# A change to a kernel

A Trainium2 kernel in raw Bass. Each change is traced through the code before it is run; then its result is given, and at the end why.

## The inputs

From the reference program:

~~~python
D_MODEL = 2048
BATCH = 1
SEQ = 128
DEPTH = 2
DEC_BATCH = 1
DEC_SEQ = 512
PAST_LEN = 128
GRID_W = 64
EPS = 1e-6
CHUNK = 64
Q_BLOCK = 128
H_A = 4
DK_A = 128
DV_A = 128
W_A = H_A * DV_A
CONV_K = 5
H_B = 8
Q_LORA = 512
KV_LORA = 256
NOPE_DIM = 128
ROPE_DIM = 64
AXIS_ROPE = ROPE_DIM // 2
DV_B = 128
W_B = H_B * DV_B
ROPE_THETA = 10000.0
SM_SCALE = (NOPE_DIM + ROPE_DIM) ** -0.5
H_C = 4
DK_C = 128
DV_C = 128
W_C = H_C * DV_C
MIX_W = W_A + W_B + W_C
SPLIT_SIZES = (H_A * DK_A, H_A * DK_A, W_A, W_A, 2 * H_A, 2 * H_A,
               Q_LORA, KV_LORA, ROPE_DIM, W_B,
               H_C * DK_C, H_C * DK_C, W_C, W_C, W_C, 2 * H_C, 2 * H_C)
N_IN = sum(SPLIT_SIZES)
kernel_name = 'hybrid_gdn_mla_mlstm_diffusion_step'
~~~

The reference program's inputs, by name, type and shape:

~~~text
x_prompt: float32 [1, 128, 2048]
x_sample: float32 [1, 512, 2048]
cache_mla_ckv: float32 [1, 2, 128, 256]
cache_mla_krope: float32 [1, 2, 128, 64]
state_gdn: float32 [1, 2, 2, 4, 128, 128]
state_mlstm_c: float32 [1, 2, 2, 4, 128, 128]
state_mlstm_n: float32 [1, 2, 2, 4, 128]
state_mlstm_m: float32 [1, 2, 2, 4]
c: float32 [1, 2048]
c_ctx: float32 [2048]
w_ada: float32 [2, 2048, 6144]
b_ada: float32 [2, 6144]
g_pre: float32 [2, 2048]
g_post: float32 [2, 2048]
w_in: float32 [2, 2048, 6496]
gdn_conv: float32 [2, 5, 1536]
gdn_a_log: float32 [2, 2, 4]
gdn_dt_bias: float32 [2, 2, 4]
gdn_norm: float32 [2, 128]
mla_q_norm: float32 [2, 512]
mla_kv_norm: float32 [2, 256]
mla_w_uq: float32 [2, 512, 1536]
mla_w_ukv: float32 [2, 256, 2048]
mlstm_b_i: float32 [2, 2, 4]
mlstm_b_f: float32 [2, 2, 4]
mlstm_norm: float32 [2, 128]
w_out: float32 [2, 2048, 2048]
~~~

## The kernel

This version passes the check below. Parts that the changes do not touch are left out, as marked.

~~~python
import math
from contextlib import ExitStack
import numpy as np
import concourse.bass as bass
from concourse import mybir
F32 = mybir.dt.float32
F32R = mybir.dt.float32r
F16 = mybir.dt.float16
ACT = mybir.ActivationFunctionType
ALU = mybir.AluOpType
AX = mybir.AxisListType.X
P = 128
DEPTH, D_MODEL, CTX, LAT = 2, 2048, 128, 512
TOK = CTX + LAT
TILES = TOK // P
HALF = TOK // 2
KT = D_MODEL // P
H_A, H_B, H_C = 4, 8, 4
Q_TILES, KV_TILES = 4, 2
PAST = 128
KEYS = TOK + PAST
EPS = 1e-6
CONV_K = 5
PADW = TOK + 8
CONVW = TOK + 4
SM_SCALE = float((128 + 64) ** -0.5)
DK_SCALE = float(P ** -0.5)
NEG = -1.0e30
LEVELS = 7
GATE_COLS = 104
ADA_HALVES = 2 * 3 * KT
STREAM = dict(gates=2, gdn=8 * H_A, mlstm=10 * H_C, mla_in=30, mla=2 * H_B, out=2 * KT)
STREAM_HALVES = sum(STREAM.values())
CELLS = 8
RAW_SLOTS = 4
C_ID, C_ONE, C_NEG, C_FOLD, C_ROPE = 0, 128, 256, 512, 640
# ... lines 37 to 43 left out
PRM_WIDTH = _at
class Stage:
    def __init__(self, name, sems, passed, book):
        self.name, self.sems, self.passed = name, sems, passed
        self.book = book.setdefault(name, {e: {} for e in sems})
        self.total = {e: self.book[e].get("", 1) for e in sems}
    def body(self, me, eng, turn):
        return Body(self, me, eng, turn)
class Body:
    def __init__(self, stage, me, eng, turn):
        self.stage, self.me, self.eng, self.n = stage, me, eng, 0
        self.base = {e: 0 if turn is None else eng.snap(turn * stage.total[e]) for e in stage.sems}
        self.seen = {}
    def value(self, who, n):
        return self.base[who] + n
    def did(self, ins, label=None):
        ins.then_inc(self.stage.sems[self.me], 1)
        self.n += 1
        if label:
            self.stage.book[self.me][label] = self.n
        return ins
    def link(self, ins, label=None):
        self.did(ins, label)
        self.eng.wait_ge(self.stage.sems[self.me], self.value(self.me, self.n))
    def wait(self, who, label):
        n = self.stage.book[who].get(label, 1)
        if self.seen.get(who, 0) < n:
            self.seen[who] = n
            self.eng.wait_ge(self.stage.sems[who], self.value(who, n))
    def end(self):
        self.stage.book[self.me][""] = self.n
        for who in self.stage.sems:
            n = self.n if who == self.me else self.stage.total[who]
            self.eng.wait_ge(self.stage.sems[who], self.value(who, n))
        self.eng.sem_inc(self.stage.passed, 1)
def build(nc, io, book):
    ctx = ExitStack()
    with ctx:
# ... lines 82 to 87 left out
        def stage(name, engines="pe act dve"):
            return Stage(name, {e: sem(f"{name}_{e}_steps") for e in engines.split()}, sem(f"{name}_passed"), book)
        h_hi = sb("h_hi", [P, KT, TOK], F32R)
        h_lo = sb("h_lo", [P, KT, TOK], F32R)
        xo = sb("xo", [P, KT, TOK])
        raw = sb("raw", [P, RAW_SLOTS, CELLS, P])
        w_hi = sb("w_hi", [P, 2, CELLS, P], F32R)
        w_lo = sb("w_lo", [P, 2, CELLS, P], F32R)
        W = sb("work", [P, 17, TOK])
        con = sb("constants", [P, C_WIDTH])
        lvl = sb("level_masks", [P, 2, LEVELS, P], F16)
        prm = sb("parameters", [P, PRM_WIDTH])
# ... lines 100 to 104 left out
        colt = sb("column_temps", [P, 12, TILES])
        hcw = sb("head_conv", [P, 3, CONV_K])
# ... lines 107 to 112 left out
        cst = sb("small_constants", [P, 3])
        pj = [ps(f"projection{i}", [P, 2, 512]) for i in range(2)]
        wa = ps("wa", [P, 1024])
        wb = ps("wb", [P, 1024])
        rows = nc.dram_tensor("rows", [5, 8, TOK], F32, kind="Internal").ap()
        x_kept = nc.dram_tensor("x_kept", [P, KT, TOK], F32, kind="Internal").ap()
        ident = con[:, C_ID:C_ID + P]
# ... lines 120 to 122 left out
        def tiled(ap):
            return ap.rearrange("p (t c) -> p t c", c=P)
        def over_tiles(ap):
            return ap.unsqueeze(1).to_broadcast([P, TILES, P])
        def over_cols(ap):
            return ap.unsqueeze(2).to_broadcast([P, TILES, P])
        def halves(ap):
# ... lines 130 to 139 stand in the diff
        split_part = sem("split_part")
        split_used = sem("split_used")
# ... lines 142 to 144 left out
        x_saved = sem("x_saved")
# ... lines 146 to 149 left out
        rows_in = [sem(f"rows_in{d}") for d in range(2)]
# ... lines 151 to 159 left out
        s_ada = stage("ada", "pe dve")
# ... lines 161 to 166 stand in the diff
        s_spl = stage("out_split", "dve pe")
# ... lines 168 to 171 left out
        def _(sp):
            sp.dma_start(con[:, :], io["constants"]).then_inc(const_in, 16)
            sp.dma_start(lvl[:, :, :, :], io["levels"]).then_inc(const_in, 16)
            sp.dma_start(cond_t[:, :, :], io["cond"]).then_inc(const_in, 16)
            sp.dma_start(xo[:, :, :], io["x"]).then_inc(x_in, 16)
# ... lines 177 to 189 left out
        def _(pool):
# ... lines 191 to 210 left out
        def _(pe):
            mm = nc.tensor.matmul
            def parts_ready(n):
                pe.wait_ge(split_done, n + 1)
            def project(out, n):
                last = None
                for half in range(2):
                    parts_ready(n + half)
                    for c in range(CELLS):
                        k = half * CELLS + c
                        for a in range(2):
                            hs = slice(a * HALF, (a + 1) * HALF)
                            o = out[:, a, 0:HALF]
                            mm(o, w_hi[:, half, c, :], h_hi[:, k, hs], start=(k == 0), stop=False)
                            mm(o, w_hi[:, half, c, :], h_lo[:, k, hs], start=False, stop=False)
                            last = mm(o, w_lo[:, half, c, :], h_hi[:, k, hs], start=False, stop=(k == KT - 1))
                    if half == 0:
                        last.then_inc(split_used, 1)
                return last
            def used_and(B, last, n, label):
# ... lines 231 to 236 stand in the diff
                    last = mm(T(out, t), T(lhs, t), T(rhs, t), start=True, stop=True)
                return last
            def transposed(out, src):
                last = None
                for t in range(TILES):
                    last = nc.tensor.transpose(T(out, t), T(src, t), ident)
                return last
            def column_sums(out, src, first=True, last=True):
                mm(out[:, 0:512], ones, src[:, 0:512], start=first, stop=last)
                return mm(out[:, 512:TOK], ones, src[:, 512:TOK], start=first, stop=last)
            pe.wait_ge(const_in, 48)
            with pe.Fori(0, DEPTH) as l:
# ... lines 249 to 269 left out
                B.end()
# ... lines 271 to 276 stand in the diff
                        B.did(pe.nop())
# ... lines 278 to 280 left out
                    B.did(last, f"columns{n}")
# ... lines 282 to 310 stand in the diff
                                B.wait("act", f"ld taken{d}{v}")
# ... lines 312 to 317 stand in the diff
                        B.wait("act", f"wT taken{d}")
                        B.wait("dve", f"kdec{d}")
                        order = [0, 1, 2, 3, 4] if d == 0 else [0, 4, 3, 2, 1]
                        for n, t in enumerate(order):
                            st = state[:, min(n, 1), 0:P]
                            last = mm(wa[:, 0:P], T(wt(11), t), T(wt(14), t), start=True, stop=(n == 0))
                            if n == 1:
                                pe.wait_ge(state_in[d], (l * H_A + h + 1) * 16)
# ... lines 326 to 332 left out
                            B.wait("act", f"vnew taken{d}{n}")
# ... lines 334 to 361 stand in the diff
                            if n:
# ... lines 363 to 368 left out
                            if n:
                                mm(wa[:, 512:512 + P], state[:, 1, P:2 * P], T(wt(10), t), start=True, stop=False)
# ... lines 371 to 384 stand in the diff
                    B.wait("act", f"cq squared{k}")
                    B.did(column_sums(wa, wt(10 + k), k == 0, k == Q_TILES - 1), f"cq sum{k}")
                for k in range(KV_TILES):
                    B.wait("act", f"ckv squared{k}")
# ... lines 389 to 394 left out
                with pe.Fori(0, H_B) as h:
                    B = s_mla.body("pe", pe, l * H_B + h)
                    n0_ = pe.snap(l * STREAM_HALVES + h * 2
# ... lines 398 to 406 left out
                    for which in range(2):
                        for k in range(Q_TILES):
                            for a in range(2):
                                hs = slice(a * HALF, (a + 1) * HALF)
# ... lines 411 to 456 left out
                with pe.Fori(0, KT // 2) as f:
                    B = s_out.body("pe", pe, l * (KT // 2) + f)
                    n0_ = pe.snap(l * STREAM_HALVES + f * 4 + (STREAM_HALVES - STREAM["out"]))
# ... lines 460 to 467 left out
        @block.scalar
# ... lines 469 to 474 stand in the diff
            act.wait_ge(const_in, 48)
# ... lines 476 to 479 left out
            with act.Fori(0, DEPTH) as l:
                act.dma_start(prm[:, :], io["params"][l, :, :]).then_inc(params_in, 16)
                act.dma_start(m0[:, :], io["m0"][l, :, :]).then_inc(m0_in, 16)
                act.wait_ge(x_in, 16)
                act.dma_start(x_kept, xo[:, :, :]).then_inc(x_saved, 16)
# ... lines 485 to 497 left out
                B.wait("pe", "gates")
# ... lines 499 to 504 left out
                B.link(A(W[0:8, 1, :], W[0:8, 1, :], ACT.Copy, scale=-1.0), "x")
# ... lines 506 to 511 stand in the diff
                B.link(A(W[0:8, 8:10, :], W[0:8, 8:10, :], ACT.Exp, scale=-1.0), "em exp")
                for d in range(2):
                    hs = slice(4 * d, 4 * d + 4)
                    act.dma_start(rows[0, hs, :], W[hs, 10 + 2 * d, :]).then_inc(rows_out, 16)
                    act.dma_start(rows[1, hs, :], W[hs, 14, :]).then_inc(rows_out, 16)
                    act.dma_start(rows[2, hs, :], W[hs, 2 + d, :]).then_inc(rows_out, 16)
# ... lines 518 to 523 stand in the diff
                B.did(act.nop())
                B.end()
                with act.Fori(0, H_A) as h:
# ... lines 527 to 560 stand in the diff
                        B.did(A(wt(7), wt(7), ACT.Exp), f"decay{d}")
                        for v in range(1, LEVELS):
                            B.wait("pe", f"ld{d}{v}")
# ... lines 564 to 574 stand in the diff
                            B.did(A(T(wt(9), t), wa[:, 0:P], ACT.Copy), f"vnew taken{d}{n}")
# ... lines 576 to 595 stand in the diff
                    for d in range(1):
                        act.dma_start(state[:, 1, 0:P], io["state_c"][l, d, h, :, :]).then_inc(cstate_in[d], 16)
                        act.dma_start(n0[:, :], io["state_n"][l, d, h, :, :]).then_inc(cstate_in[d], 16)
# ... lines 599 to 621 stand in the diff
                        if d == 0:
                            B.wait("dve", "hB ready")
                            act.dma_start(state[:, 1, 0:P], io["state_c"][l, 1, h, :, :]).then_inc(cstate_in[1], 16)
                            act.dma_start(n0[:, :], io["state_n"][l, 1, h, :, :]).then_inc(cstate_in[1], 16)
# ... lines 626 to 631 stand in the diff
                    rsqrt(B, wt(7), wa[:, 0:TOK], wt(7), 1.0 / P, "h rstd")
                    for d in range(2):
                        act.wait_ge(cstate_out[d], (l * H_C + h + 1) * 32)
# ... lines 635 to 637 left out
                act.dma_start(flat(15, 2 * P), io["cache_ckv"][l, :, :]).then_inc(cache_in, 16)
# ... lines 639 to 653 stand in the diff
                B.wait("dve", "cache split")
# ... lines 655 to 658 left out
                B.wait("pe", f"cq sum{Q_TILES - 1}")
                rsqrt(B, wt(10), wa[:, 0:TOK], wt(10), 1.0 / (Q_TILES * P), "cq rstd", mid="cq logged")
                B.wait("pe", f"ckv sum{KV_TILES - 1}")
# ... lines 662 to 664 left out
                B.wait("dve", "ckv normed")
# ... lines 666 to 702 left out
        def _(dve):
            V = nc.vector
            tt, ts, stt = V.tensor_tensor, V.tensor_scalar, V.scalar_tensor_tensor
            def sigmoid_from_exp(B, ap, label=None):
                B.link(ts(ap, ap, 1.0, None, ALU.add))
                B.link(V.reciprocal(ap, ap), label)
# ... lines 709 to 716 left out
            with dve.Fori(0, DEPTH) as l:
# ... lines 718 to 788 left out
                for d, M in ((0, MF), (1, MB)):
                    B.did(tt(W[0:8, 8 + d, :], M, W[0:8, 11 + 2 * d, :], ALU.add), "em")
# ... lines 791 to 851 stand in the diff
                        B.did(tt(tiled(wt(15)), tiled(wt(2)), over_cols(colt[:, 3, :]), ALU.mult), f"kbg{d}")
# ... lines 853 to 860 stand in the diff
                            if n == 0:
# ... lines 862 to 869 left out
                                B.link(tt(T(wt(4), t), T(wt(4), t), wa[:, 512:512 + P], ALU.add), f"o taken{d}{n}")
# ... lines 871 to 882 stand in the diff
                    B.wait("pe", "v turned")
                    B.did(V.tensor_copy(wt(4), wb[:, 0:TOK]), "v turned taken")
                    for d in range(2):
                        last_at = P - 1 if d == 0 else 0
                        dve.wait_ge(crows_in[d], (l * H_C + h + 1) * 48)
                        dve.wait_ge(cstate_in[d], (l * H_C + h + 1) * 32)
                        B.did(ts(state[:, 1, P:2 * P], ones, n0[:, 0:1], None, ALU.mult), f"n rep{d}")
                        B.link(ts(colt[:, 0, :], tokc[:, 3 + d, :, bass.ds(h + 4 * d, 1)].rearrange("p t o -> p (t o)"), 1.0, None, ALU.mult))
                        B.did(tt(colt[:, 4, :].unsqueeze(2), colt[:, 0, :].unsqueeze(2),
                                 tiled(wt(5))[:, :, last_at:last_at + 1], ALU.subtract))
                        B.link(tt(tiled(wt(8)), over_cols(colt[:, 0, :]), tiled(wt(5)), ALU.subtract))
                        B.link(tt(tiled(wt(8)), tiled(wt(8)), over_tiles(neg(d)), ALU.add), f"gap{d}")
                        B.did(tt(wt(10), wt(0), wt(6), ALU.mult))
                        B.wait("act", f"wk col{d}")
                        B.did(tt(tiled(wt(11)), tiled(wt(3)), over_cols(colt[:, 5, :]), ALU.mult))
                        B.wait("pe", f"qk{d}")
# ... lines 899 to 916 left out
                                B.link(tt(T(wt(12), t), T(wt(12), t), q, ALU.add))
# ... lines 918 to 928 stand in the diff
# ... lines 929 to 931 left out
# ... lines 932 to 939 stand in the diff
# ... lines 940 to 945 left out
                B.wait("act", "cq rstd")
# ... lines 947 to 950 left out
                B.wait("act", "ckv rstd")
# ... lines 952 to 1000 left out
    depth, rows_, _ = w.shape
# ... lines 1002 to 1006 left out
    depth, rows_, _ = w.shape
# ... lines 1008 to 1012 left out
    at = np.arange(64)
# ... lines 1014 to 1023 left out
    at = np.arange(LAT)
# ... lines 1025 to 1030 left out
    lvl = np.zeros((P, 2, LEVELS, P), np.float32)
# ... lines 1032 to 1045 left out
    con, lvl = constants()
    L = DEPTH
    def cols(a, n):
        return a.reshape(L, n, P).transpose(0, 2, 1)
    at = np.cumsum([0, 512, 512, 512, 512, 8, 8, 512, 256, 64, 1024, 512, 512, 512, 512, 512, 8, 8])
    qa, ka, va, za, ga, ba, cq, ckv, kr, zb, qc, kc, vc, oc, zc, ic, fc = at[:17]
    def tile(first, n=0):
        return first + n * P + np.arange(P)
    gates = np.full(P, -1)
# ... lines 1055 to 1096 left out
    for _ in range(2):
# ... lines 1098 to 1109 left out
~~~

## The check

Each version is built for the chip and then run in the instruction-level simulator with its race detector on. The run must end, and the outputs must be finite and agree with the reference within bounds. A version can fail by a data race, a semaphore race, a deadlock, NaN or inf, wrong values, a read of memory that it has not written, or a refusal by the build. The simulator fills memory that was never written with NaN and refuses most reads of bytes that still belong to an earlier tile.

## Change 1, to the kernel above

~~~diff
--- before.py
+++ after.py
@@ -130,10 +130,16 @@
             return ap.rearrange("p (a n) -> p a n", a=2)
         def wt(i):
             return W[:, i, :]
+        def xt(i):
+            return xo[:, i, :]
+        lvt = [wt(12), xt(9)]
+        row_g, row_beta = [wt(5), xt(10)], [wt(6), xt(11)]
         def T(ap, t):
             return ap[:, t * P:(t + 1) * P]
-        def flat(i, n):
-            return W[:, i:i + 2, :].rearrange("p a n -> p (a n)")[:, 0:n]
+        def flat(i, n, of=W):
+            return of[:, i:i + 2, :].rearrange("p a n -> p (a n)")[:, 0:n]
+        pads = [flat(9, PADW), flat(11, PADW), flat(13, PADW)]
+        convs = [flat(15, CONVW), flat(10, CONVW, xo), flat(7, CONVW)]
         raw_full = [sem(f"raw_full{s}") for s in range(RAW_SLOTS)]
         raw_free = [sem(f"raw_free{s}") for s in range(RAW_SLOTS)]
         split_done = sem("split_done")
@@ -161,6 +167,7 @@
         s_norm = stage("norm")
         s_gate = stage("gates")
         s_gdn = stage("gdn")
+        s_mli = stage("mlstm_in", "pe act")
         s_mls = stage("mlstm")
         s_min = stage("mla_in")
         s_mla = stage("mla")
@@ -231,6 +238,38 @@
                 last.then_inc(split_used, 1)
                 pe.wait_ge(split_used, n + 2)
                 B.did(pe.nop(), label)
+            class Ahead:
+                def __init__(self, B, n, tiles):
+                    self.B, self.n, self.tiles, self.at, self.unsaid = B, n, tiles, 0, None
+                def say(self):
+                    if self.unsaid is not None:
+                        pe.wait_ge(split_used, self.n + (2 * self.unsaid + 4))
+                        self.B.did(pe.nop(), f"ahead{self.unsaid}")
+                        self.unsaid = None
+                def cells(self, count):
+                    for _ in range(count):
+                        j, k = divmod(self.at, KT)
+                        if j == self.tiles:
+                            break
+                        self.say()
+                        if k == 0 and j >= 2:
+                            self.B.wait("act", f"ahead taken{j - 2}")
+                        half, c = divmod(k, CELLS)
+                        if c == 0:
+                            parts_ready(self.n + (2 * j + half))
+                        for a in range(2):
+                            hs, o = slice(a * HALF, (a + 1) * HALF), pj[j % 2][:, a, 0:HALF]
+                            mm(o, w_hi[:, half, c, :], h_hi[:, k, hs], start=(k == 0), stop=False)
+                            mm(o, w_hi[:, half, c, :], h_lo[:, k, hs], start=False, stop=False)
+                            last = mm(o, w_lo[:, half, c, :], h_hi[:, k, hs], start=False, stop=(k == KT - 1))
+                        if c == CELLS - 1:
+                            last.then_inc(split_used, 1)
+                        if k == KT - 1:
+                            self.unsaid = j
+                        self.at += 1
+                def finish(self):
+                    self.cells(self.tiles * KT - self.at)
+                    self.say()
             def each_tile(out, lhs, rhs):
                 last = None
                 for t in range(TILES):
@@ -271,6 +310,9 @@
                 layer0 = pe.snap(l * STREAM_HALVES)
                 B = s_gate.body("pe", pe, l)
                 used_and(B, project(pj[0], layer0), layer0 + 2, "gates")
+                for j in range(4):
+                    B.wait("act", "log" if j < 2 else f"ahead taken{j - 2}")
+                    used_and(B, project(pj[j % 2], layer0 + (2 * j + 2)), layer0 + (2 * j + 4), f"ahead{j}")
                 for n, (label, src) in enumerate((("cum", 10), ("cum", 12), ("beta", 14), ("aF", 0), ("aB", 1))):
                     B.wait("dve", label)
                     if n in (0, 2, 3, 4):
@@ -282,29 +324,31 @@
                 B.end()
                 with pe.Fori(0, H_A) as h:
                     B = s_gdn.body("pe", pe, l * H_A + h)
-                    n0_ = pe.snap(l * STREAM_HALVES + h * 8 + STREAM["gates"])
-                    used_and(B, project(pj[0], n0_), n0_ + 2, "q")
-                    used_and(B, project(pj[1], n0_ + 2), n0_ + 2 + 2, "k")
-                    B.wait("act", "q taken")
-                    used_and(B, project(pj[0], n0_ + 4), n0_ + 4 + 2, "v")
+                    ahead = Ahead(B, pe.snap(l * STREAM_HALVES + h * 8 + (STREAM["gates"] + 8)), 4)
+                    ahead.cells(12)
                     B.wait("act", "q squared")
-                    B.did(column_sums(wa, wt(16)), "q sum")
+                    B.did(column_sums(wa, wt(9)), "q sum")
+                    ahead.cells(4)
                     B.wait("act", "k squared")
-                    B.did(column_sums(wb, wt(16)), "k sum")
+                    B.did(column_sums(wb, wt(11)), "k sum")
+                    ahead.cells(8)
                     B.wait("dve", "k normed")
                     B.did(transposed(wa, wt(1)), "k turned")
+                    ahead.cells(8)
                     B.wait("dve", "v silu")
-                    B.did(transposed(wb, wt(15)), "v turned")
+                    B.did(transposed(wb, wt(4)), "v turned")
+                    ahead.say()
                     for d in range(2):
                         B.wait("dve", f"kb{d}")
                         B.wait("act", "v turned taken")
                         B.did(each_tile(wa, wt(1), wt(14)), f"kk{d}")
                         B.did(each_tile(wb, wt(1), wt(0)), f"qk{d}")
+                        ahead.cells(2)
                         for v in range(LEVELS):
                             B.wait("dve", f"level{d}{v}")
                             last = None
                             for t in range(TILES):
-                                last = mm(T(wa, t), T(wt(12), t), ident if v == 0 else T(wt(10), t),
+                                last = mm(T(wa, t), T(lvt[v % 2], t), ident if v == 0 else T(wt(10), t),
                                           start=True, stop=True)
                             B.did(last, f"ld{d}{v}")
                             if v:
@@ -312,6 +356,7 @@
                                 if v < LEVELS - 1:
                                     B.did(each_tile(wb, wt(11), wt(13)), f"dld{d}{v}")
                                 B.did(each_tile(wa, wt(13), wt(11)), f"dldT{d}{v}")
+                            ahead.cells(1 + v % 2)
                         B.wait("dve", f"inverse{d}")
                         B.wait("dve", f"kbg{d}")
                         B.did(each_tile(wa, wt(15), wt(11)), f"wT{d}")
@@ -334,28 +379,34 @@
                             last = mm(wa[:, 512:512 + P], T(wt(9), t), T(wt(16), t), start=(n == 0), stop=True)
                             B.did(last, f"o{d}{n}")
                             B.did(mm(wb[:, 0:P], T(wt(10), t), T(wt(9), t), start=True, stop=True), f"kv{d}{n}")
+                            ahead.cells(1)
+                            if n == TILES - 1:
+                                ahead.cells((3 + d) * KT - ahead.at)
+                                ahead.say()
                             B.wait("dve", f"o taken{d}{n}")
-                    used_and(B, project(pj[1], n0_ + 6), n0_ + 6 + 2, "z")
                     B.wait("act", "o squared")
                     B.did(column_sums(wa, wt(6)), "o sum")
                     B.end()
+                B = s_mli.body("pe", pe, l)
+                n0_ = pe.snap(l * STREAM_HALVES + (STREAM["gates"] + STREAM["gdn"] + 8))
+                used_and(B, project(pj[0], n0_), n0_ + 2, "z")
+                B.end()
                 with pe.Fori(0, H_C) as h:
                     B = s_mls.body("pe", pe, l * H_C + h)
-                    n0_ = pe.snap(l * STREAM_HALVES + h * 10 + (STREAM["gates"] + STREAM["gdn"]))
-                    for j, name in enumerate(("q", "k", "v", "o", "z")):
-                        if j >= 2:
-                            B.wait("act", ("q taken", "k taken", "v taken")[j - 2])
-                        used_and(B, project(pj[j % 2], n0_ + 2 * j), n0_ + 2 * j + 2, name)
-                        if j == 3:
-                            B.did(transposed(wa, wt(1)), "k turned")
-                            B.wait("act", "v taken")
-                            B.did(transposed(wb, wt(2)), "v turned")
+                    ahead = Ahead(B, pe.snap(l * STREAM_HALVES + h * 10 + (STREAM["gates"] + STREAM["gdn"] + 10)), 5)
+                    ahead.cells(4)
+                    B.wait("act", "k taken")
+                    B.did(transposed(wa, wt(1)), "k turned")
+                    B.wait("act", "v taken")
+                    B.did(transposed(wb, wt(2)), "v turned")
+                    ahead.cells(12)
                     for d in range(2):
                         B.wait("dve", "v turned taken")
                         B.wait("act", "k turned taken")
                         if d:
                             B.wait("dve", "hB ready")
                         B.did(each_tile(wa, wt(1), wt(0)), f"qk{d}")
+                        ahead.cells(4)
                         B.wait("dve", f"s{d}")
                         order = [0, 1, 2, 3, 4] if d == 0 else [0, 4, 3, 2, 1]
                         for n, t in enumerate(order):
@@ -371,14 +422,16 @@
                             B.did(mm(wa[:, 512:512 + P], ones, T(wt(9), t), start=(n == 0), stop=True), f"numden{d}{n}")
                             mm(wb[:, 0:P], T(wt(11), t), T(wt(4), t), start=True, stop=True)
                             B.did(mm(wb[:, P:2 * P], T(wt(11), t), ones, start=True, stop=True), f"kv{d}{n}")
+                            ahead.cells(4 + 2 * d)
                             B.wait("dve", f"h taken{d}{n}")
+                    ahead.finish()
                     B.wait("act", "h squared")
                     B.did(column_sums(wa, wt(6)), "h sum")
                     B.end()
                 B = s_min.body("pe", pe, l)
                 n0_ = pe.snap(l * STREAM_HALVES + (STREAM["gates"] + STREAM["gdn"] + STREAM["mlstm"]))
-                for j in range(15):
-                    if j >= 2:
+                for j in range(5, 15):
+                    if j >= 7:
                         B.wait("act", f"taken{j - 2}")
                     used_and(B, project(pj[j % 2], n0_ + 2 * j), n0_ + 2 * j + 2, f"tile{j}")
                 for k in range(Q_TILES):
@@ -469,6 +522,13 @@
         def _(act):
             A = nc.scalar.activation
             act.preload_act_table_set("natural_log_exp_and_others")
+            def sigmoid(B, out, src, label):
+                B.link(A(out, src, ACT.Exp, scale=-1.0))
+                B.link(A(out, out, ACT.Ln, bias=1.0))
+                B.did(A(out, out, ACT.Exp, scale=-1.0), label)
+            def take(B, j, dst):
+                B.wait("pe", f"ahead{j}")
+                B.did(A(halves(dst), pj[j % 2][:, :, 0:HALF], ACT.Copy), f"ahead taken{j}")
             def rsqrt(B, out, src, tmp, scale, label, post=1.0, mid=None):
                 B.link(A(tmp, src, ACT.Ln, bias=cst[:, 0:1], scale=scale), mid)
                 B.link(A(out, tmp, ACT.Exp, scale=-0.5, bias=(cst[:, 1:2] if post != 1.0 else 0.0)), label)
@@ -506,6 +566,9 @@
                 B.link(A(W[0:8, 2:4, :], xx, ACT.Abs))
                 B.link(A(W[0:8, 2:4, :], W[0:8, 2:4, :], ACT.Exp, scale=-1.0))
                 B.link(A(W[0:8, 2:4, :], W[0:8, 2:4, :], ACT.Ln, bias=1.0), "log")
+                act.wait_ge(x_saved, (l + 1) * 16)
+                take(B, 0, xt(4))
+                take(B, 1, xt(5))
                 B.wait("dve", "wi")
                 B.link(A(W[0:8, 6:8, :], W[0:8, 6:8, :], ACT.Exp), "wi exp")
                 B.wait("dve", "em")
@@ -518,6 +581,8 @@
                     act.dma_start(rows[3, hs, :], W[hs, 6 + d, :]).then_inc(rows_out, 16)
                     act.dma_start(rows[4, hs, :], W[hs, 8 + d, :]).then_inc(rows_out, 16)
                     act.dma_start(io["new_m"][l, d, :, :], mout[hs, d:d + 1]).then_inc(rows_out, 16)
+                take(B, 2, xt(6))
+                take(B, 3, xt(7))
                 B.wait("pe", "columns4")
                 B.link(A(tokc[:, :, :, :].rearrange("p k t h -> p (k t h)"), wb[:, 0:5 * TILES * 8], ACT.Copy))
                 act.wait_ge(rows_out, (l + 1) * (12 * 16))
@@ -527,34 +592,39 @@
                     B = s_gdn.body("act", act, l * H_A + h)
                     now = act.snap((l * H_A + h + 1) * 16)
                     act.dma_start(state[:, 1, 0:P], io["state_gdn"][l, 0, h, :, :]).then_inc(state_in[0], 16)
-                    for j, kind in ((5, 0), (6, 1)):
-                        act.dma_start(wt(j), rows[kind, bass.ds(h, 1), :].partition_broadcast(P)).then_inc(rows_in[0], 16)
-                    def padded(src, i):
-                        B.did(A(flat(9, PADW)[:, 2:2 + CTX], src[:, 0, 0:CTX], ACT.Copy))
-                        B.did(A(flat(9, PADW)[:, 6 + CTX:6 + HALF], src[:, 0, CTX:HALF], ACT.Copy))
-                        B.did(A(flat(9, PADW)[:, 6 + HALF:6 + TOK], src[:, 1, 0:HALF], ACT.Copy), f"{'qkv'[i]} taken")
+                    for tile, kind in ((row_g[0], 0), (row_beta[0], 1)):
+                        act.dma_start(tile, rows[kind, bass.ds(h, 1), :].partition_broadcast(P)).then_inc(rows_in[0], 16)
                     B.wait("dve", "zeros")
-                    for i, x in enumerate("qkv"):
-                        B.wait("pe", x)
-                        if i:
-                            B.wait("dve", f"{'qkv'[i - 1]} conv")
-                        padded(pj[i % 2], i)
-                        B.wait("dve", f"{x} conv")
-                        B.did(A(flat(13, CONVW), flat(11, CONVW), ACT.Exp, scale=-1.0), f"{x} exp")
-                        if i < 2:
-                            B.wait("dve", f"{x} silu")
-                            B.did(A(wt(16), wt(15), ACT.Square), f"{x} squared")
-                            B.wait("pe", f"{x} sum")
-                            rsqrt(B, wt(16), (wa if i == 0 else wb)[:, 0:TOK], wt(16), 1.0, f"{x} rstd",
-                                  DK_SCALE if i == 0 else 1.0)
+                    for i in range(3):
+                        B.did(A(pads[i][:, 2:2 + CTX], xt(4 + i)[:, 0:CTX], ACT.Copy))
+                        B.did(A(pads[i][:, 6 + CTX:6 + TOK], xt(4 + i)[:, CTX:TOK], ACT.Copy), f"{'qkv'[i]} padded")
+                    for i in range(2):
+                        B.wait("dve", f"{'qk'[i]} conv")
+                        sigmoid(B, pads[i][:, 0:CONVW], convs[i], f"{'qk'[i]} sigmoid")
+                    B.wait("dve", "q silu")
+                    B.did(A(wt(9), wt(0), ACT.Square), "q squared")
+                    B.wait("dve", "v conv")
+                    sigmoid(B, pads[2][:, 0:CONVW], convs[2], "v sigmoid")
+                    B.wait("dve", "k silu")
+                    B.did(A(wt(11), wt(1), ACT.Square), "k squared")
+                    B.wait("pe", "q sum")
+                    rsqrt(B, wt(10), wa[:, 0:TOK], wt(10), 1.0, "q rstd", DK_SCALE)
+                    B.wait("pe", "k sum")
+                    rsqrt(B, wt(12), wb[:, 0:TOK], wt(12), 1.0, "k rstd")
+                    for tile, kind in ((row_g[1], 0), (row_beta[1], 1)):
+                        act.dma_start(tile, rows[kind, bass.ds(h + 4, 1), :].partition_broadcast(P)).then_inc(rows_in[1], 16)
+                    sigmoid(B, xt(9), xt(7), "z sigmoid")
                     B.wait("pe", "k turned")
                     B.did(A(wt(2), wa[:, 0:TOK], ACT.Copy))
                     B.wait("pe", "v turned")
                     B.did(A(wt(3), wb[:, 0:TOK], ACT.Copy), "v turned taken")
+                    B.wait("act", "v padded")
+                    take(B, 0, xt(4))
+                    take(B, 1, xt(5))
                     for d in range(2):
                         act.wait_ge(rows_in[d], (l * H_A + h + 1) * 32)
                         B.wait("dve", f"cols{d}")
-                        B.did(A(wt(8), wt(5), ACT.Exp), f"eg{d}")
+                        B.did(A(wt(8), row_g[d], ACT.Exp), f"eg{d}")
                         B.did(A(colt[:, 2, :], colt[:, 0, :], ACT.Exp), f"eg col{d}")
                         B.did(A(colt[:, 5, :], colt[:, 4, :], ACT.Exp), f"kdec col{d}")
                         B.wait("dve", f"gap{d}")
@@ -564,11 +634,6 @@
                             B.did(A(wt(13), wa[:, 0:TOK], ACT.Copy), f"ld taken{d}{v}")
                         B.wait("pe", f"wT{d}")
                         B.did(A(wt(12), wa[:, 0:TOK], ACT.Copy, scale=-1.0), f"wT taken{d}")
-                        if d == 0:
-                            B.wait("dve", "rows free")
-                            for j, kind in ((5, 0), (6, 1)):
-                                act.dma_start(wt(j), rows[kind, bass.ds(h + 4, 1), :].partition_broadcast(P))\
-                                    .then_inc(rows_in[1], 16)
                         for n in range(TILES):
                             t = n if d == 0 or n == 0 else TILES - n
                             B.wait("pe", f"vnew{d}{n}")
@@ -576,20 +641,24 @@
                             if n == 0:
                                 B.wait("dve", f"state{d}0")
                                 act.dma_start(io["new_gdn"][l, d, h, :, :], state[:, 0, 0:P]).then_inc(state_out[d], 16)
+                        if d == 1:
+                            B.wait("dve", "z ready")
+                        take(B, 2 + d, xt(6 + d))
                         if d == 0:
                             B.wait("dve", f"state0{TILES - 1}")
                             act.dma_start(state[:, 1, 0:P], io["state_gdn"][l, 1, h, :, :]).then_inc(state_in[1], 16)
                     B.wait("dve", "o whole")
                     B.did(A(wt(6), wt(4), ACT.Square), "o squared")
-                    B.wait("pe", "z")
-                    B.did(A(halves(wt(8)), pj[1][:, :, 0:HALF], ACT.Copy))
-                    B.did(A(halves(wt(9)), pj[1][:, :, 0:HALF], ACT.Exp, scale=-1.0), "z exp")
                     B.wait("pe", "o sum")
                     rsqrt(B, wt(7), wa[:, 0:TOK], wt(7), 1.0 / P, "o rstd")
                     for d in range(2):
                         act.wait_ge(state_out[d], now)
                     B.did(act.nop())
                     B.end()
+                B = s_mli.body("act", act, l)
+                B.wait("pe", "z")
+                B.did(A(halves(xt(8)), pj[0][:, :, 0:HALF], ACT.Copy))
+                B.end()
                 with act.Fori(0, H_C) as h:
                     B = s_mls.body("act", act, l * H_C + h)
                     now = act.snap((l * H_C + h + 1) * 16)
@@ -599,23 +668,21 @@
                         for j in range(3):
                             act.dma_start(wt(5 + j), rows[2 + j, bass.ds(h + 4 * d, 1), :].partition_broadcast(P))\
                                 .then_inc(crows_in[d], 16)
-                    B.wait("pe", "q")
-                    B.did(A(halves(wt(0)), pj[0][:, :, 0:HALF], ACT.Copy, scale=DK_SCALE), "q taken")
-                    B.wait("pe", "k")
-                    B.did(A(halves(wt(1)), pj[1][:, :, 0:HALF], ACT.Copy), "k taken")
-                    B.wait("pe", "v")
-                    B.did(A(halves(wt(2)), pj[0][:, :, 0:HALF], ACT.Copy), "v taken")
+                    B.did(A(wt(1), xt(5), ACT.Copy), "k taken")
+                    B.did(A(wt(2), xt(6), ACT.Copy), "v taken")
+                    B.did(A(wt(0), xt(4), ACT.Copy, scale=DK_SCALE), "q taken")
                     B.wait("pe", "k turned")
                     B.did(A(wt(3), wa[:, 0:TOK], ACT.Copy), "k turned taken")
-                    B.wait("pe", "o")
-                    B.did(A(halves(wt(13)), pj[1][:, :, 0:HALF], ACT.Exp, scale=-1.0), "o exp")
-                    B.wait("pe", "z")
-                    B.did(A(halves(wt(14)), pj[0][:, :, 0:HALF], ACT.Copy))
-                    B.did(A(halves(wt(15)), pj[0][:, :, 0:HALF], ACT.Exp, scale=-1.0), "z exp")
                     for d in range(2):
                         B.wait("dve", f"gap{d}")
                         B.did(A(wt(8), wt(8), ACT.Exp), f"decay{d}")
                         B.did(A(colt[:, 5, :], colt[:, 4, :], ACT.Exp), f"wk col{d}")
+                        if d == 0:
+                            sigmoid(B, wt(13), xt(7), "o sigmoid")
+                            sigmoid(B, wt(15), xt(8), "z sigmoid")
+                            B.wait("act", "q taken")
+                            take(B, 0, xt(4))
+                            take(B, 1, xt(5))
                         B.wait("dve", f"state{d}0")
                         act.dma_start(io["new_c"][l, d, h, :, :], state[:, 0, 0:P]).then_inc(cstate_out[d], 16)
                         act.dma_start(io["new_n"][l, d, h, :, :], state[:, 0, P:P + 1]).then_inc(cstate_out[d], 16)
@@ -626,6 +693,9 @@
                             for j in range(3):
                                 act.dma_start(wt(5 + j), rows[2 + j, bass.ds(h + 4, 1), :].partition_broadcast(P))\
                                     .then_inc(crows_in[1], 16)
+                    B.wait("dve", "oz ready")
+                    for j in range(2, 5):
+                        take(B, j, xt(4 + j))
                     B.wait("dve", "h whole")
                     B.did(A(wt(6), wt(12), ACT.Square), "h squared")
                     B.wait("pe", "h sum")
@@ -639,15 +709,18 @@
                 kp = flat(8, KEYS)
                 for a in range(2):
                     act.dma_start(kp[64 * a:64 * a + 64, TOK:KEYS], io["cache_kr"][l, :, :]).then_inc(cache_in, 16)
-                for j in range(15):
+                for j in range(5):
+                    B.did(A(wt(j), xt(4 + j), ACT.Copy), f"taken{j}")
+                for j in range(5, 15):
                     B.wait("pe", f"tile{j}")
                     if j < 7:
                         B.did(A(halves(wt(j)), pj[j % 2][:, :, 0:HALF], ACT.Copy), f"taken{j}")
                     else:
                         if j >= 9:
                             B.wait("dve", f"zb{j - 2}")
-                        B.did(A(halves(wt(10 + 2 * (j % 2))), pj[j % 2][:, :, 0:HALF], ACT.Exp, scale=-1.0))
-                        B.did(A(halves(wt(11 + 2 * (j % 2))), pj[j % 2][:, :, 0:HALF], ACT.Copy), f"taken{j}")
+                        e, x = wt(10 + 2 * (j % 2)), wt(11 + 2 * (j % 2))
+                        B.link(A(halves(x), pj[j % 2][:, :, 0:HALF], ACT.Copy), f"taken{j}")
+                        sigmoid(B, e, x, f"zb sigmoid{j}")
                 act.dma_start(io["new_kr"][l, :, :], W[0:64, 6, 0:CTX]).then_inc(latent_out, 16)
                 act.wait_ge(cache_in, (l + 1) * 48)
                 B.wait("dve", "zb14")
@@ -791,61 +864,70 @@
                 B.end()
                 with dve.Fori(0, H_A) as h:
                     B = s_gdn.body("dve", dve, l * H_A + h)
-                    pad, cv, sg = flat(9, PADW), flat(11, CONVW), flat(13, CONVW)
-                    B.did(V.memset(pad[:, 0:2], 0.0))
-                    B.did(V.memset(pad[:, 2 + CTX:6 + CTX], 0.0))
-                    B.did(V.memset(pad[:, 6 + TOK:8 + TOK], 0.0), "zeros")
+                    for pad in pads:
+                        B.did(V.memset(pad[:, 0:2], 0.0))
+                        B.did(V.memset(pad[:, 2 + CTX:6 + CTX], 0.0))
+                        B.did(V.memset(pad[:, 6 + TOK:8 + TOK], 0.0), "zeros")
                     cw = PRM["conv"]
                     for i in range(3):
-                        ins = ts(hcw[:, i, :], prm[:, bass.ds(h * CONV_K + (cw + i * H_A * CONV_K), CONV_K)],
-                                 1.0, None, ALU.mult)
-                        B.link(ins)
-                    for i, x in enumerate("qkv"):
-                        B.wait("act", f"{x} taken")
-                        B.link(ts(cv, pad[:, 0:CONVW], hcw[:, i, 0:1], None, ALU.mult))
+                        B.link(ts(hcw[:, i, :], prm[:, bass.ds(h * CONV_K + (cw + i * H_A * CONV_K), CONV_K)],
+                                  1.0, None, ALU.mult))
+                    def conv(i):
+                        x, cv = "qkv"[i], convs[i]
+                        B.wait("act", f"{x} padded")
+                        B.link(ts(cv, pads[i][:, 0:CONVW], hcw[:, i, 0:1], None, ALU.mult))
                         for j in range(1, CONV_K):
-                            B.link(stt(cv, pad[:, j:j + CONVW], hcw[:, i, j:j + 1], cv, ALU.mult, ALU.add),
+                            B.link(stt(cv, pads[i][:, j:j + CONVW], hcw[:, i, j:j + 1], cv, ALU.mult, ALU.add),
                                    f"{x} conv" if j == CONV_K - 1 else None)
-                        B.wait("act", f"{x} exp")
-                        sigmoid_from_exp(B, sg)
-                        y = wt(15)
-                        B.did(tt(y[:, 0:CTX], cv[:, 0:CTX], sg[:, 0:CTX], ALU.mult))
-                        B.link(tt(y[:, CTX:TOK], cv[:, CTX + 4:CONVW], sg[:, CTX + 4:CONVW], ALU.mult), f"{x} silu")
-                        if i < 2:
-                            B.wait("act", f"{x} rstd")
-                            B.link(tt(wt(i), y, wt(16), ALU.mult), f"{x} normed")
+                    def silu(i, y):
+                        x, cv = "qkv"[i], convs[i]
+                        B.wait("act", f"{x} sigmoid")
+                        B.did(tt(y[:, 0:CTX], cv[:, 0:CTX], pads[i][:, 0:CTX], ALU.mult))
+                        B.link(tt(y[:, CTX:TOK], cv[:, CTX + 4:CONVW], pads[i][:, CTX + 4:CONVW], ALU.mult), f"{x} silu")
+                    conv(0)
+                    conv(1)
+                    silu(0, wt(0))
+                    conv(2)
+                    silu(1, wt(1))
+                    silu(2, wt(4))
+                    B.wait("act", "q rstd")
+                    B.did(tt(wt(0), wt(0), wt(10), ALU.mult), "q normed")
+                    B.wait("act", "k rstd")
+                    B.link(tt(wt(1), wt(1), wt(12), ALU.mult), "k normed")
+                    B.wait("act", "z sigmoid")
+                    B.link(tt(xt(8), xt(7), xt(9), ALU.mult), "z ready")
                     B.wait("act", "v turned taken")
                     for d in range(2):
                         dve.wait_ge(rows_in[d], (l * H_A + h + 1) * 32)
                         last_at = P - 1 if d == 0 else 0
                         B.did(ts(colt[:, 0, :], tokc[:, d, :, bass.ds(h + 4 * d, 1)].rearrange("p t o -> p (t o)"), 1.0, None, ALU.mult))
                         B.link(ts(colt[:, 1, :], tokc[:, 2, :, bass.ds(h + 4 * d, 1)].rearrange("p t o -> p (t o)"), 1.0, None, ALU.mult))
-                        B.link(tt(colt[:, 4, :].unsqueeze(2), tiled(wt(5))[:, :, last_at:last_at + 1],
+                        B.link(tt(colt[:, 4, :].unsqueeze(2), tiled(row_g[d])[:, :, last_at:last_at + 1],
                                   colt[:, 0, :].unsqueeze(2), ALU.subtract), f"cols{d}")
-                        B.did(tt(wt(14), wt(1), wt(6), ALU.mult), f"kb{d}")
-                        B.link(tt(tiled(wt(7)), tiled(wt(5)), over_cols(colt[:, 0, :]), ALU.subtract))
+                        B.did(tt(wt(14), wt(1), row_beta[d], ALU.mult), f"kb{d}")
+                        B.link(tt(tiled(wt(7)), tiled(row_g[d]), over_cols(colt[:, 0, :]), ALU.subtract))
                         B.link(tt(tiled(wt(7)), tiled(wt(7)), over_tiles(neg(d)), ALU.add), f"gap{d}")
                         B.wait("act", f"decay{d}")
                         B.wait("pe", f"kk{d}")
                         B.link(tt(wt(9), wa[:, 0:TOK], wt(7), ALU.mult))
+                        D, DT = wt(10), wt(11)
+                        def blocks(v, label=None):
+                            B.link(tt(tiled(lvt[v % 2]), tiled(wt(9)), over_tiles(lvl[:, d, v, :]), ALU.mult), label)
+                        blocks(0, f"level{d}0")
                         B.wait("pe", f"qk{d}")
-                        B.link(tt(wt(16), wb[:, 0:TOK], wt(7), ALU.mult))
-                        D, DT, L = wt(10), wt(11), wt(12)
-                        for v in range(LEVELS):
-                            if v > 0:
-                                B.wait("pe", f"ld{d}{v - 1}")
-                            B.link(tt(tiled(L), tiled(wt(9)), over_tiles(lvl[:, d, v, :]), ALU.mult), f"level{d}{v}")
-                            if v == 0:
-                                B.link(tt(tiled(DT), over_tiles(ident), tiled(L), ALU.subtract))
-                                B.wait("pe", f"ld{d}0")
-                                B.link(tt(tiled(D), over_tiles(ident), tiled(wa[:, 0:TOK]), ALU.subtract))
-                            else:
-                                if v < LEVELS - 1:
-                                    B.wait("pe", f"dld{d}{v}")
-                                    B.did(tt(D, D, wb[:, 0:TOK], ALU.subtract))
-                                B.wait("pe", f"dldT{d}{v}")
-                                B.link(tt(DT, DT, wa[:, 0:TOK], ALU.subtract),
-                                       f"inverse{d}" if v == LEVELS - 1 else None)
+                        B.did(tt(wt(16), wb[:, 0:TOK], wt(7), ALU.mult))
+                        B.link(tt(tiled(DT), over_tiles(ident), tiled(lvt[0]), ALU.subtract))
+                        blocks(1)
+                        B.wait("pe", f"ld{d}0")
+                        B.link(tt(tiled(D), over_tiles(ident), tiled(wa[:, 0:TOK]), ALU.subtract), f"level{d}1")
+                        for v in range(1, LEVELS):
+                            if v < LEVELS - 1:
+                                blocks(v + 1)
+                                B.wait("pe", f"dld{d}{v}")
+                                B.did(tt(D, D, wb[:, 0:TOK], ALU.subtract))
+                            B.wait("pe", f"dldT{d}{v}")
+                            B.link(tt(DT, DT, wa[:, 0:TOK], ALU.subtract),
+                                   f"inverse{d}" if v == LEVELS - 1 else f"level{d}{v + 1}")
                         B.wait("act", f"kdec col{d}")
                         B.link(tt(colt[:, 3, :], colt[:, 1, :], colt[:, 2, :], ALU.mult))
                         B.did(tt(tiled(wt(14)), tiled(wt(3)), over_cols(colt[:, 1, :]), ALU.mult))
@@ -853,8 +935,6 @@
                         B.wait("act", f"wT taken{d}")
                         B.did(tt(wt(13), wt(0), wt(8), ALU.mult))
                         B.did(tt(tiled(wt(10)), tiled(wt(2)), over_cols(colt[:, 5, :]), ALU.mult), f"kdec{d}")
-                        if d == 0:
-                            B.did(V.memset(cst[:, 2:3], 0.0), "rows free")
                         for n in range(TILES):
                             t = n if d == 0 or n == 0 else TILES - n
                             B.wait("pe", f"kv{d}{n}")
@@ -871,12 +951,9 @@
                         if d == 0:
                             dve.wait_ge(state_out[0], (l * H_A + h + 1) * 16)
                     B.did(V.memset(cst[:, 2:3], 0.0), "o whole")
-                    B.wait("act", "z exp")
-                    sigmoid_from_exp(B, wt(9))
-                    B.link(tt(wt(8), wt(8), wt(9), ALU.mult))
                     B.wait("act", "o rstd")
                     B.link(stt(wt(4), wt(4), par("gdn_norm", 1), wt(7), ALU.mult, ALU.mult))
-                    B.did(tt(xo[:, bass.ds(h, 1), :].rearrange("p a n -> p (a n)"), wt(4), wt(8), ALU.mult))
+                    B.did(tt(xo[:, bass.ds(h, 1), :].rearrange("p a n -> p (a n)"), wt(4), xt(8), ALU.mult))
                     B.end()
                 with dve.Fori(0, H_C) as h:
                     B = s_mls.body("dve", dve, l * H_C + h)
@@ -918,11 +995,10 @@
                         if d == 0:
                             dve.wait_ge(cstate_out[0], (l * H_C + h + 1) * 32)
                             B.did(V.memset(cst[:, 2:3], 0.0), "hB ready")
+                            B.wait("act", "z sigmoid")
+                            B.link(tt(wt(14), xt(8), wt(15), ALU.mult), "oz ready")
+                            B.did(tt(wt(14), wt(14), wt(13), ALU.mult))
                     B.did(V.memset(cst[:, 2:3], 0.0), "h whole")
-                    sigmoid_from_exp(B, wt(13))
-                    sigmoid_from_exp(B, wt(15))
-                    B.link(tt(wt(14), wt(14), wt(15), ALU.mult))
-                    B.link(tt(wt(14), wt(14), wt(13), ALU.mult))
                     B.wait("act", "h rstd")
                     B.link(stt(wt(12), wt(12), par("mlstm_norm", 1), wt(7), ALU.mult, ALU.mult))
                     B.did(tt(xo[:, bass.ds(h + (H_A + H_B), 1), :].rearrange("p a n -> p (a n)"), wt(12), wt(14), ALU.mult))
@@ -932,8 +1008,7 @@
                 kvl = h_lo[:, 4:7, :].rearrange("p a n -> p (a n)")
                 for j in range(7, 15):
                     e, x = wt(10 + 2 * (j % 2)), wt(11 + 2 * (j % 2))
-                    B.wait("act", f"taken{j}")
-                    sigmoid_from_exp(B, e)
+                    B.wait("act", f"zb sigmoid{j}")
                     B.did(tt(xo[:, H_A + j - 7, :], x, e, ALU.mult), f"zb{j}")
                 B.wait("pe", "tile14")
                 dve.wait_ge(cache_in, (l + 1) * 48)
~~~

### Trace

1. The hunks in order:
   - New views: `xt(i)` over `xo`, `lvt`, `row_g`, `row_beta`, `pads`, `convs`.
   - Stage `s_mli` on pe and act.
   - PE class `Ahead`, which streams projections into `pj` in cells and announces them by a nop.
   - Gate stage: four more projections.
   - GDN on PE: `cells` and `say` between matmuls, and `wa`/`wb` sums from `wt(9)`, `wt(11)`.
   - `s_mli` projects z; mLSTM PE uses five tiles ahead; `s_min` starts at j=5.
   - ACT: `sigmoid` and `take` into `xt(4..8)`, and both row sets loaded early.
   - DVE: three pads and convs, levels alternating between `wt(12)` and `xt(9)`, products moved.

2. Stream indices. The gate stage's four new projections take halves 2..9. GDN head h starts at 2+8+8h, so h=0 gives 10, h=1 gives 18 and h=3 gives 34..41. GDN ends at 34, so the last head fetches mLSTM q, k, v, o. `s_mli` takes 34+8=42, the z tile. mLSTM head 0 starts at 44 and head 3 at 74, the start of mla_in (2+32+40=74), with five tiles; `s_min` goes on at j=5. The old first tile waited `split_used` for n0+2+2; `say` waits for n+2j+4, equal at j=0. The indices agree.

3. Is `xo` still needed when `take(B, 0, xt(4))` writes it? `act.wait_ge(x_saved, (l + 1) * 16)` precedes it, and the gate stage ends before DVE writes xo 10 and 11 through `convs[1]`. Results go to xo 0..3 and 12..15 before mla_in, where act copies `xt(4..8)` to `wt(0..4)` ahead of `zb sigmoid7`, on which DVE's first write of xo 4 waits. Closed.

4. Do `row_g[1]` and `row_beta[1]` (xo 10, 11) overwrite the k conv too early? The DMA follows `B.wait("pe", "k sum")`; that sum waits for `k squared`, which waits for `k silu`, DVE's last read of `convs[1]`. That chain orders it.

5. z and the levels share `xt(9)`. DVE's `B.link(tt(xt(8), xt(7), xt(9), ALU.mult), "z ready")` completes before `blocks(1)` writes it. `blocks(v + 1)` reuses the buffer of `ld{v-1}`: at v=1 DVE has waited `ld0`, at v=2 `dldT1`, at v=5 `dldT4`; each comes after the needed ld on PE. At v=6 no block is written. `ld2` writes `wa` only after `level{d}2`, the DT update that read it. Closed.

6. Can the takes deadlock? In mLSTM `cells` runs 4+12=16, then 4, then 4 per n. Index 32 falls at d=0, n=3; `say` announces tile 1 before waiting for `ahead taken0`. ACT needs only PE's earlier `k turned` and `ahead0`, DVE's `gap0` and its own steps before take 0. With d=0 at 40, d=1 adds 4, then 6 per n, so index 64 falls at n=3; it announces tile 3 and waits for `ahead taken2`, which ACT reaches after `state10` and `oz ready`. `finish` runs 74..79 and announces tile 4. No cycle shows.

7. GDN counts: 12+4+8+8=32. Each d adds 2, seven levels 1,2,1,2,1,2,1 = 10, then one per n. For d=0 it is 44 before n, 48 after n=3, 49 after n=4. `(3+d)*KT - at` is then -1, an empty range. For d=1 it is 61, then 64 after n=2; later `cells` break, and the last `say` at n=4 announces tile 3. ACT takes 2 and 3 follow the n loops, and take 3 waits `z ready`. That part ends as intended.

8. Now the announcing nop. The old order was `last.then_inc(split_used, 1)`, `pe.wait_ge(split_used, n + 2)`, `B.did(pe.nop(), label)`: the waited matmul was the last PE work issued, so every earlier step had finished. `Ahead` instead sets `self.unsaid = j` and announces at the next call. What stands between?

9. First trip in GDN: `cells(12)`, `q sum`, `cells(4)`. The index becomes 16 and `unsaid` 0. Next comes `B.did(column_sums(wb, wt(11)), "k sum")`, whose last matmul raises `gdn_pe_steps` by one. Then `cells(8)` calls `say`: the wait is for the increment of tile 0's last matmul, issued before `k sum`. It does not cover `k sum`. The nop then raises the same `gdn_pe_steps`.

10. Does PE order cover it? The Trainium skill, on PSUM, says matmuls complete in program order, but a nop runs on the sequencer, which waits only for earlier dispatch, so its increment can fire while a matmul is in flight. Here q sum is step 1, k sum step 2 and the nop step 3. ACT's wait for `k sum` asks for value 2; q sum's 1 plus the nop's 1 can supply it. ACT would then read `wb` for `k rstd` while PE writes it. No PE wait on its own steps lies between.

11. The pattern recurs: after `cells(8)` reaches 32, `v turned` is issued before `ahead.say()`; at d=0, n=4, `kv04` precedes the nop for tile 2; at d=1, `kv14` precedes the nop for tile 3. In mLSTM the index is 16 before `qk0`, and the nop follows it. The gate's and `s_mli`'s projections keep the old `used_and` order and are sound.

12. Is `wb` otherwise safe? PE's `v turned` follows `k normed`, which waits `k rstd`; `kk0` follows `v turned taken`. The remaining shared buffers, such as `wt(12)` under wT, are separated by `kv` waits.

13. Forecast: data flow, counts and stream order hold. The weak place is the delayed nop, which raises the step semaphore without order against a matmul's increment of the same semaphore while ACT or DVE waits on it. That is a semaphore race, first met at `k sum`, with an early `wb` read as its consequence. Some doubt remains over whether the detector orders a nop behind the matmuls of its engine.

Verdict before the run: it fails with a semaphore race (chance of passing: 46 in 100).

### Result

The version failed with a semaphore race.

~~~text
SemaphoreRace: Activation (I-4710) waits for semaphore $149 gdn_pe_steps >= 2, which can be met by PE (I-1149) (incremented it to 2) and also by PE (I-1153) (incremented it to 3): on hardware the wait may pass after either.
~~~

## Trying a fix

Steps 9 and 10 found this: PE I-1149 matches `k sum`, raising gdn_pe_steps to 2, and I-1153 the nop of `say`, raising it to 3, while I-4710 waits for 2. `say` must first wait for PE's own earlier steps; that covers step 11's places.

~~~diff
--- before.py
+++ after.py
@@ -245,4 +245,5 @@
                     if self.unsaid is not None:
                         pe.wait_ge(split_used, self.n + (2 * self.unsaid + 4))
+                        pe.wait_ge(self.B.stage.sems["pe"], self.B.value("pe", self.B.n))
                         self.B.did(pe.nop(), f"ahead{self.unsaid}")
                         self.unsaid = None
~~~

Every counted PE step issued before the nop must now have landed, so the nop's increment cannot stand in for one of them. No step is added, so labels and totals stay. The wait needs only PE work already issued, and its count is at least 1 at every `say`, so no new deadlock arises. The `split_used` wait still covers the projection itself. The main risk is a second fault that the race hid, in the shared `xo` buffers or in left-out lines. Chance of passing: 77 in 100.

The patched version failed with a data race.

~~~text
RaceCondition: Single-core race (core 0)
READ(work) without proper synchronization with prior op WRITE(work) which is Activation instruction #351, but this READ is only synchronized with Activation instructions through #350.
Prior Instruction I-5005 : ACT Activation out=[dt.float32@work_set:[[10880, 128], [1, 640]]] in=[dt.float32@xo_set+2560:[[10240, 128], [1, 640]], 0, 0.08838834764831845, 0] func=ActivationFunctionType.Copy  update:S[mlstm_act_steps]++1
Current Instruction I-6608 : DVE TensorTensor wait:S[mlstm_dve_steps]>=R[DVE_tmp_6605] out=[dt.float32@work_set+6400:[[10880, 128], [1, 640]]] in=[dt.float32@work_set:[[10880, 128], [1, 640]], dt.float32@work_set+3840:[[10880, 128], [1, 640]]] op=AluOpType.mult  update:S[mlstm_dve_steps]++1
~~~

### A second try, on top of the first

The semaphore race is gone, and a data race that it hid now shows. ACT I-5005 is `q taken`: it copies `xt(4)` to `wt(0)` with scale DK_SCALE, 0.0883. DVE I-6608 is `B.did(tt(wt(10), wt(0), wt(6), ALU.mult))`, ordered only behind ACT #350 where #351 wrote. The old order was q, k, v, so PE's wait for `v taken`, passed on through `v turned`, covered q as well. Change 1 moved `q taken` behind `v taken`, the likely #350, so that chain stops one copy short. PE's `qk0` is covered, since it waits for `k turned taken`, after q. Only the DVE product needs its own wait for `q taken`; this keeps the change's copy order, which lets PE turn k and v first.

~~~diff
--- before.py
+++ after.py
@@ -971,4 +971,5 @@
                         B.link(tt(tiled(wt(8)), over_cols(colt[:, 0, :]), tiled(wt(5)), ALU.subtract))
                         B.link(tt(tiled(wt(8)), tiled(wt(8)), over_tiles(neg(d)), ALU.add), f"gap{d}")
+                        B.wait("act", "q taken")
                         B.did(tt(wt(10), wt(0), wt(6), ALU.mult))
                         B.wait("act", f"wk col{d}")
~~~

DVE now waits for the ACT step that writes `wt(0)`; ACT's increments before it come in queue order, so no other step can supply the count. ACT reaches `q taken` without waiting for DVE in this body, so no cycle arises, and at d=1 the wait is already seen. GDN ran without a report before this point, but the rest of mLSTM and mla_in may still hide a fault of the same kind in moved copies or left-out lines. Chance of passing: 80 in 100.

The patched version passed the check.

The run confirms both patches together; neither was shown to pass alone, and the patched version was not run on a chip. The first cures the semaphore race, but PE stands at each delayed announcement until its earlier counted steps have finished. The second cures the data race and keeps the k, v, q copy order.

## Why change 1 failed

The deciding rule is the Trainium skill's PSUM page: a nop's increment waits only for earlier dispatch, so it is no completion signal. Before the change, `used_and` waited for its own last matmul, issued after every earlier step, so its nop was ordered. A chip could be harmed: ACT would read `wb` for "k rstd" while TensorE writes it (not run).

The second fault falls under another rule: a wait for one label covers only that step and the steps ordered before it, even when it is passed on through another engine. DVE's read of `wt(0)` had been covered because q was copied first.

The trace in hindsight. Steps 8 to 10 decided it and hold, and the doubt in step 13 about the detector is settled: it reported the race.

Step 13's "data flow, counts and stream order hold" is false on data flow. The trace did not name the unordered read of `wt(0)` in mLSTM; the second run reported it, and the patched version orders it. Step 12's "The remaining shared buffers" were not listed, so that sweep gave no cover. The counts in steps 2, 6 and 7 recount correctly.

To carry over. When a nop that raises a step semaphore is moved later on PE, check each wait that counts a matmul issued before the nop but does not count the nop itself: the nop's increment must be ordered after the increments that the wait counts, or after the wait itself. When copies are reordered, recheck each reader that relied on a later copy's label.
